# Transformer block with three gated attention branches and a squared-ReLU MLP

A Trainium2 kernel in Tile, and a series of changes to it. Each change is traced through the code, then its result is given.

The kernel builds a list `steps`, and each step streams one weight block through the four-slot `raw` ring, splits it into `hi` and `lo` F32R parts on ScalarE and VectorE, and runs its matmuls into PSUM. A main loop over the steps runs `pre`, one `advance()` of the queued generators in `tasks`, the `post` of the step before as `late()`, a `fetch` three steps ahead, and then the step's own `mm`. The generators carry most of the first two norms and of the compressed-key work, the attention and the token-to-feature transposes in slices between the matmul steps, and `drain` finishes a named generator before its result is read. Large activations share six slots of tag `big`, and attention and MLP scratch share the tags of pool `att`. `tc.manual_schedule()` is entered, and semaphores come from the tracked accesses of each tile.

## The inputs

The reference program's inputs, by name, type and shape:

~~~text
x: float32 [1, 256, 2048]
w_in: float32 [1, 2048, 11800]
cmp_pos: float32 [1, 2, 32, 128]
cmp_w1: float32 [1, 2, 4096, 256]
cmp_w2: float32 [1, 2, 256, 128]
swa_sinks: float32 [1, 8]
w_branch: float32 [1, 3, 1024, 2048]
w_out: float32 [1, 2048, 2048]
w_mlp_in: float32 [1, 2048, 8192]
w_mlp_out: float32 [1, 8192, 2048]
norm_mix: float32 [1, 2048]
norm_mlp: float32 [1, 2048]
norm_final: float32 [2048]
rel_bias: float32 [32, 24]
~~~

## The kernel

This version passes the check below.

~~~python
from contextlib import ExitStack
import concourse.bass as bass
import concourse.tile as tile
from concourse import mybir
from concourse._compat import with_exitstack
from concourse.masks import make_identity
F32 = mybir.dt.float32
F32R = mybir.dt.float32r
AF = mybir.ActivationFunctionType
OP = mybir.AluOpType
AX = mybir.AxisListType
S = 256
D = 2048
KT = D // 128
FF = 8192
NEG = -1e30
TINY = 1e-30
EPS = 1e-6
SCALE = 128.0 ** -0.5
NB = 383
AHEAD = 3
RAWS = 4
AQ, AKC, AVC, AKS, AVS, AKW, AVW = 0, 1024, 1280, 1536, 1792, 2048, 2304
BQ, BK, BV = 2584, 3608, 3864
CQ, CK, CV = 4120, 5144, 5400
GATE = 5656
@with_exitstack
def hybrid_block(ctx: ExitStack, tc: tile.TileContext, x, w_in, cmp_pos, cmp_w1, cmp_w2, swa_sinks,
                 w_branch, w_out, w_mlp_in, w_mlp_out, norm_mix, norm_mlp, norm_final, rel_bias,
                 onehot, rmask, cmask, out):
    nc = tc.nc
    big = ctx.enter_context(tc.tile_pool(name="big", bufs=6))
    ring = ctx.enter_context(tc.tile_pool(name="ring", bufs=4))
    cst = ctx.enter_context(tc.tile_pool(name="cst", bufs=1))
    att = ctx.enter_context(tc.tile_pool(name="att", bufs=1))
    psum = ctx.enter_context(tc.tile_pool(name="psum", bufs=2, space=bass.MemoryType.PSUM))
    dram = ctx.enter_context(tc.tile_pool(name="dram", bufs=1, space=bass.MemoryType.DRAM))
    ctx.enter_context(tc.manual_schedule())
    def bigt(shape, dt, name):
        return big.tile(shape, dt, name=name, tag="big")
    def bank(name="bank"):
        return psum.tile([128, 512], F32, name=name, tag="at")
    def obank(name="obank"):
        return psum.tile([128, 512], F32, name=name, tag="o")
    def pair(name="pair"):
        return psum.tile([128, 2, 512], F32, name=name, tag="mm")
    steps = []
    tasks = []
    def add(src, a, b, mm, pre=None, post=None):
        steps.append((src, a, b, mm, pre, post))
    loaded = {}
    def load(j):
        src, a, b = steps[j][:3]
        loaded[j] = ring.tile([128, a, b], F32, name="raw", tag="raw", bufs=RAWS)
        nc.sync.dma_start(loaded[j], src)
    def fetch(j):
        if j not in loaded:
            load(j)
        raw = loaded.pop(j)
        a, b = steps[j][1:3]
        hi = ring.tile([128, a, b], F32R, name="hi", tag="hi")
        lo = ring.tile([128, a, b], F32R, name="lo", tag="lo")
        nc.scalar.activation(hi, raw, AF.Copy)
        nc.vector.tensor_tensor(lo, raw, hi.bitcast(F32), op=OP.subtract)
        return hi, lo
    def advance():
        while tasks:
            try:
                next(tasks[0][1])
                return
            except StopIteration:
                tasks.pop(0)
    def drain(name):
        while any(t[0] == name for t in tasks):
            advance()
    xt = bigt([128, 2, D], F32, "xt")
    def load_x(c0, c1):
        nc.sync.dma_start(xt[:, :, c0:c1], x[0, :, c0:c1].rearrange("(t p) d -> p t d", p=128))
    ident = cst.tile([128, 128], F32, name="ident")
    make_identity(nc, ident)
    mix_rows = att.tile([16, 128], F32, name="mix_rows", tag="Lc")
    nc.scalar.dma_start(mix_rows, norm_mix[0].rearrange("(a b) -> a b", b=128))
    rows = att.tile([80, 128], F32, name="rows", tag="P1l")
    nc.gpsimd.dma_start(rows[0:16, :], norm_mlp[0].rearrange("(a b) -> a b", b=128))
    nc.gpsimd.dma_start(rows[16:80, :], cmp_pos[0].rearrange("a l d -> (a l) d"))
    warm = cst.tile([128, 1], F32, name="warm")
    nc.vector.memset(warm, 0.0)
    nc.scalar.activation(warm, warm, AF.Exp)
    rb = cst.tile([32, 24], F32, name="rb")
    nc.gpsimd.dma_start(rb, rel_bias)
    oh = att.tile([32, NB], F32, name="oh", tag="P0")
    nc.gpsimd.dma_start(oh, onehot)
    rm = att.tile([24, NB], F32, name="rm", tag="hu")
    nc.gpsimd.dma_start(rm, rmask)
    cm = cst.tile([128, 2, 16], F32, name="cm")
    nc.gpsimd.dma_start(cm, cmask)
    sink = cst.tile([128, 8], F32, name="sink")
    nc.gpsimd.dma_start(sink, swa_sinks.to_broadcast([128, 8]))
    w2 = att.tile([128, 2, 2, 128], F32, name="w2", tag="P1")
    nc.gpsimd.dma_start(w2, cmp_w2[0].rearrange("s (a p) d -> p s a d", p=128))
    nhalf = cst.tile([128, 2], F32, name="nhalf")
    nc.vector.memset(nhalf, -0.5)
    ones = att.tile([128, 128], F32, name="ones", tag="Lc")
    nc.vector.memset(ones, 1.0)
    hm = cst.tile([128, 4], F32, name="hm")
    nc.vector.tensor_reduce(hm, ident.rearrange("p (h c) -> p h c", h=4), axis=AX.X, op=OP.add)
    part = cst.tile([128, 2, 4], F32, name="part")
    rs = cst.tile([128, 2], F32, name="rs")
    rsh = cst.tile([128, 2], F32, name="rsh")
    rbc = cst.tile([128, 256], F32, name="rbc")
    gains = cst.tile([128, 96], F32, name="gains")
    HT = [bigt([128, 8, 512], F32R, f"HT{i}") for i in range(2)]
    def split_scaled(tiles, k, src, g0):
        d = [tiles[(k + a) // 8][:, (k + a) % 8] for a in range(2)]
        g = [gains[:, g0 + k + a:g0 + k + a + 1] for a in range(2)]
        for a in range(2):
            nc.scalar.activation(d[a][:, 0:256], src[:, a], AF.Copy, scale=g[a])
        for a in range(2):
            nc.vector.scalar_tensor_tensor(d[a][:, 256:512], src[:, a], g[a], d[a][:, 0:256].bitcast(F32),
                                           op0=OP.mult, op1=OP.subtract)
    def gain_columns(src, c0, n):
        pc = obank("pc")
        nc.tensor.transpose(pc[:, 0:n], src, ident[0:n, 0:n])
        nc.vector.tensor_copy(gains[:, c0:c0 + n], pc[:, 0:n])
    def x_block(i):
        b = bank("xT").rearrange("p (a q) -> p a q", a=2)
        for a in range(2):
            k = 2 * i + a
            for tt in range(2):
                nc.tensor.transpose(b[:, a, tt * 128:(tt + 1) * 128], xt[:, tt, k * 128:(k + 1) * 128], ident)
        split_scaled(HT, 2 * i, b, 0)
    def first_norm():
        for _ in range(8):
            yield
        for c in range(4):
            for tt in range(2):
                squares(xt, tt, c)
            yield
        nc.vector.tensor_reduce(rs, part, axis=AX.X, op=OP.add)
        nc.vector.tensor_scalar(rs, rs, 1.0 / D, EPS, op0=OP.mult, op1=OP.add)
        nc.gpsimd.tensor_tensor(rs, rs, nhalf, op=OP.pow)
        nc.vector.tensor_scalar(rsh, rs, 0.5, None, op0=OP.mult)
        diag = att.tile([128, 2, 128], F32, name="diag", tag="L0")
        for tt in range(2):
            nc.vector.tensor_scalar(diag[:, tt], ident, rs[:, tt:tt + 1], None, op0=OP.mult)
        yield
        pr = obank("pr")
        nc.tensor.matmul(pr[:, 0:256], ones, diag.rearrange("p t q -> p (t q)"), start=True, stop=True)
        nc.vector.tensor_copy(rbc, pr[:, 0:256])
        yield
        gain_columns(rows, 16, 80)
    def bias_rows():
        pr = obank("pr")
        nc.tensor.matmul(pr[0:24, 0:NB], rb, oh, start=True, stop=True)
        nc.vector.tensor_tensor(rm, pr[0:24, 0:NB], rm, op=OP.add)
        yield
        nc.gpsimd.dma_start(scr[:, :, 0:NB], rm[:, None, :].to_broadcast([24, RB, NB]))
        load_master(0, 0)
        yield
    RB = 16
    scr = dram.tile([24, RB, 384], F32, name="scr")
    masters = {}
    def load_master(m, g):
        t = att.tile([128, 4, 256], F32, name="master")
        for a in range(128 // RB):
            nc.gpsimd.dma_start(
                t[a * RB:(a + 1) * RB],
                bass.AP(tensor=scr.tensor, offset=scr.offset + (m * 8 + g * 4) * RB * 384 + 127 - a * RB,
                        ap=[[383, RB], [RB * 384, 4], [1, 256]]))
        masters[m, g] = t
    def dmajor(w, c0, rhs, evac, kts=KT, pre=None, cuts=(0, 4, 8, 12, 16)):
        st = {}
        for k0, k1 in zip(cuts, cuts[1:]):
            src = w[k0 * 128:k1 * 128, c0:c0 + 256].rearrange("(k p) c -> p k c", p=128)
            def mm(hi, lo, k0=k0, k1=k1):
                if k0 == 0:
                    st["ps"] = pair()
                ps = st["ps"]
                for k in range(k1 - k0):
                    kt = k0 + k
                    r = rhs(kt)
                    for c in range(2):
                        cs = slice(c * 128, (c + 1) * 128)
                        if kt:
                            nc.tensor.matmul(ps[:, c, 0:256], lo[:, k, cs], r[:, 0:256],
                                             start=False, stop=False)
                        nc.tensor.matmul(ps[:, c, :], hi[:, k, cs], r, start=kt == 0, stop=kt == kts - 1)
                        if not kt:
                            nc.tensor.matmul(ps[:, c, 0:256], lo[:, k, cs], r[:, 0:256],
                                             start=False, stop=False)
            add(src, k1 - k0, 256, mm, pre if k0 == 0 else None,
                (lambda: evac(st["ps"])) if k1 == kts else None)
    def tmajor(w, c0, n, lhs, evac, kts=KT, kc=2, pre=None):
        st = {}
        for k0 in range(0, kts, kc):
            src = w[k0 * 128:(k0 + kc) * 128, c0:c0 + n].rearrange("(k p) c -> p k c", p=128)
            def mm(hi, lo, k0=k0):
                if k0 == 0:
                    st["ps"] = pair()
                ps = st["ps"]
                for k in range(kc):
                    kt = k0 + k
                    l = lhs(kt)
                    for tt in range(2):
                        o = ps[:, tt, 0:n]
                        lh = l[:, tt * 128:(tt + 1) * 128]
                        ll = l[:, 256 + tt * 128:256 + (tt + 1) * 128]
                        nc.tensor.matmul(o, lh, hi[:, k], start=kt == 0, stop=False)
                        nc.tensor.matmul(o, lh, lo[:, k], start=False, stop=False)
                        nc.tensor.matmul(o, ll, hi[:, k], start=False, stop=kt == kts - 1)
            add(src, kc, n, mm, pre if k0 == 0 else None,
                (lambda: evac(st["ps"])) if k0 + kc == kts else None)
    def hT(kt):
        return HT[kt // 8][:, kt % 8]
    def by_column(dst):
        nc.vector.tensor_tensor(dst, dst, rbc[:, None, :].to_broadcast([128, 2, 256]), op=OP.mult)
    def evac_d(dst, scaled=True):
        def f(ps):
            if scaled:
                drain("N")
            t = att.tile([128, 2, 256], F32, name="half")
            nc.scalar.activation(t, ps[:, :, 256:512], AF.Copy)
            nc.vector.tensor_tensor(dst, ps[:, :, 0:256], t, op=OP.add)
            if scaled:
                by_column(dst)
        return f
    def by_row(dst, ps, c0, n, func, scale):
        for tt in range(2):
            nc.scalar.activation(dst[:, tt], ps[:, tt, c0:c0 + n], func, scale=scale[:, tt:tt + 1])
    w = w_in[0]
    qT, kT, vt = {}, {}, {}
    def proj_q(m, c0, g):
        def pre():
            if g == 0:
                qT[m] = att.tile([128, 8, 256], F32, name="qT", bufs=2)
        def ev(ps):
            evac_d(qT[m][:, 2 * g:2 * g + 2])(ps)
        dmajor(w, c0 + g * 256, hT, ev, pre=pre)
    def proj_k(key, c0, scaled=True, **kw):
        def ev(ps):
            kT[key] = att.tile([128, 2, 256], F32, name="kv", tag="kv", bufs=4)
            evac_d(kT[key], scaled)(ps)
        dmajor(w, c0, hT, ev, **kw)
    def store_v(key, ps):
        v = vt[key] = att.tile([128, 2, 2, 256], F32R, name="vt", bufs=3)
        for tt in range(2):
            nc.scalar.activation(v[:, 0, tt], ps[:, tt, 0:256], AF.Copy, scale=rs[:, tt:tt + 1])
        for tt in range(2):
            nc.vector.scalar_tensor_tensor(v[:, 1, tt], ps[:, tt, 0:256], rs[:, tt:tt + 1],
                                           v[:, 0, tt].bitcast(F32), op0=OP.mult, op1=OP.subtract)
    def proj_v(key, c0):
        def ev(ps):
            store_v(key, ps)
        tmajor(w, c0, 256, hT, ev, kc=4)
    agate = cst.tile([128, 2, 24], F32, name="agate")
    def proj_vw():
        def ev(ps):
            store_v("w", ps)
            by_row(agate, ps, 256, 24, AF.Tanh, rsh)
            nc.vector.tensor_scalar(agate, agate, 1.0, 0.5, op0=OP.add, op1=OP.mult)
            tasks.append(("A", attn_a(0)))
            tasks.append(("A", attn_a(1)))
        tmajor(w, AVW, 280, hT, ev, kc=2)
    XF = {}
    craw = {}
    cps = {}
    kcT = cst.tile([128, 2, 32], F32, name="kcT")
    nc.vector.memset(kcT, 0.0)
    vcr = cst.tile([128, 2, 128], F32, name="vcr")
    fold = cst.tile([128, 32], F32, name="fold")
    nc.vector.tensor_reduce(fold, ident.rearrange("p (j c) -> p c j", j=4), axis=AX.X, op=OP.add)
    def build_blocks(s, key):
        if s == 0:
            XF["t"] = att.tile([128, 2, 32, 32], F32, name="xf", tag="qT", bufs=2)
            nc.vector.memset(XF["t"][:, :, :, 30:32], 0.0)
        xf = XF["t"][:, s]
        k = kT[key]
        by_column(k)
        for a in range(2):
            p = gains[:, 32 + s * 32 + a * 16:32 + s * 32 + (a + 1) * 16]
            for v in range(2):
                nc.vector.tensor_tensor(
                    xf[:, a * 16:(a + 1) * 16, v * 15:(v + 1) * 15],
                    k[:, v, a * 16:a * 16 + 240].rearrange("p (c b) -> p b c", b=16),
                    p[:, :, None].to_broadcast([128, 16, 15]), op=OP.add)
            yield
        yield
    def load_cmp(n):
        i, q = divmod(n, 4)
        if q == 0:
            craw[i] = bigt([128, 16, 256], F32, "craw")
        r0 = ((i % 2) * 16 + q * 4) * 128
        nc.sync.dma_start(craw[i][:, q * 4:(q + 1) * 4],
                          cmp_w1[0, i // 2, r0:r0 + 512, :].rearrange("(k p) c -> p k c", p=128))
    def compress(i):
        s, h = divmod(i, 2)
        if h == 0:
            drain("X%d" % s)
            cps[s] = obank("cps")
        ps = cps[s]
        for q in range(4):
            for j in range(4):
                nc.tensor.matmul(ps[j * 32:(j + 1) * 32, 0:256], XF["t"][:, s, h * 16 + q * 4 + j],
                                 craw[i][:, q * 4 + j], start=h == 0 and q == 0, stop=h == 1 and q == 3,
                                 skip_group_check=True)
        if h == 1:
            tasks.append(("C%d" % s, finish(s, ps)))
    def finish(s, ps):
        yield
        cs = att.tile([128, 256], F32, name="cs", tag="Lc")
        nc.vector.tensor_copy(cs, ps[:, 0:256])
        yield
        yield
        pt = bank("cT")
        u = pt[:, 0:60].rearrange("p (a c) -> p a c", a=2)
        for a in range(2):
            nc.tensor.matmul(u[:, a], cs[:, a * 128:(a + 1) * 128], fold[:, 0:30], start=True, stop=True)
        yield
        uu = att.tile([128, 2, 30], F32, name="uu")
        v = att.tile([128, 2, 30], F32, name="uv")
        nc.vector.tensor_copy(uu, u)
        nc.vector.tensor_tensor(v, uu, uu, op=OP.mult)
        nc.vector.tensor_tensor(v, v, uu, op=OP.mult)
        nc.vector.scalar_tensor_tensor(v, v, 0.044715, uu, op0=OP.mult, op1=OP.add)
        yield
        nc.scalar.activation(v, v, AF.Tanh, scale=0.7978845608028654)
        nc.vector.scalar_tensor_tensor(v, v, 1.0, uu, op0=OP.add, op1=OP.mult)
        if s == 0:
            nc.vector.tensor_scalar(uu, v, 0.5, None, op0=OP.mult)
            yield
            pk = bank("kc")
            for a in range(2):
                nc.tensor.matmul(pk[:, 0:30], w2[:, 0, a], uu[:, a], start=a == 0, stop=a == 1)
            yield
            nc.vector.tensor_copy(kcT[:, :, 0:15], pk[:, 0:30].rearrange("p (g c) -> p g c", g=2))
        else:
            gr = att.tile([128, 2, 2, 4, 32], F32, name="gr", tag="L1")
            nc.vector.memset(gr, 0.0)
            for a in range(2):
                for g in range(2):
                    nc.vector.tensor_scalar(gr[:, a, g, :, 0:15],
                                            v[:, a, None, g * 15:(g + 1) * 15].to_broadcast([128, 4, 15]),
                                            0.5, None, op0=OP.mult)
            yield
            pk = bank("vc")
            for g in range(2):
                for a in range(2):
                    nc.tensor.matmul(pk[:, g * 128:(g + 1) * 128], gr[:, a, g].rearrange("p h c -> p (h c)"),
                                     w2[:, 1, a], start=a == 0, stop=a == 1)
            yield
            nc.vector.tensor_copy(vcr, pk[:, 0:256].rearrange("p (g d) -> p g d", g=2))
        yield
    oT = {}
    def new_o(m):
        if m not in oT:
            oT[m] = bigt([128, 8, 512], F32R, "oT")
    def core(m, g, q, k, v, o, first, last, gate):
        M = masters[m, g]
        h0 = 4 * g
        qp = att.tile([128, 2, 4, 128], F32R, name="qp", tag="P0")
        kp = att.tile([128, 2, 256], F32R, name="kp", tag="P1")
        for p, src in ((kp, k[:, g]), (qp, q[:, h0:h0 + 4, 128:256])):
            nc.scalar.activation(p[:, 0], src, AF.Copy)
            nc.vector.tensor_tensor(p[:, 1], src, p[:, 0].bitcast(F32), op=OP.subtract)
        yield
        passes = ((0, 0), (0, 1), (1, 0))
        L1 = att.tile([128, 4, 256], F32, name="L1", tag="L1")
        L0 = att.tile([128, 4, 128], F32, name="L0", tag="L0")
        sb = []
        for i in range(2):
            b = bank("s1").rearrange("p (h k) -> p h k", h=2)
            for h in range(2):
                for n, (a, c) in enumerate(passes):
                    nc.tensor.matmul(b[:, h], qp[:, a, 2 * i + h], kp[:, c], start=n == 0, stop=n == 2)
            sb.append(b)
        yield
        for i in range(2):
            nc.vector.scalar_tensor_tensor(L1[:, 2 * i:2 * i + 2], sb[i], SCALE,
                                           M[:, 2 * i:2 * i + 2], op0=OP.mult, op1=OP.add)
        b = bank("s0").rearrange("p (h k) -> p h k", h=4)
        for h in range(4):
            nc.tensor.matmul(b[:, h], q[:, h0 + h, 0:128], k[:, g, 0:128], start=True, stop=True)
        yield
        nc.vector.scalar_tensor_tensor(L0, b, SCALE, M[:, :, 128:256], op0=OP.mult, op1=OP.add)
        if g == 0 and last:
            load_master(m, 1)
        nm = att.tile([128, 2, 4], F32, name="nm", bufs=2)
        nc.vector.tensor_reduce(nm[:, 1], L1, axis=AX.X, op=OP.max, negate=True)
        nc.vector.tensor_reduce(nm[:, 0], L0, axis=AX.X, op=OP.max, negate=True)
        sk = None
        if m == 1:
            sk = sink[:, None, h0:h0 + 4].to_broadcast([128, 2, 4])
            nc.vector.scalar_tensor_tensor(nm, sk, -1.0, nm, op0=OP.mult, op1=OP.min)
        yield
        sm = att.tile([128, 2, 4], F32, name="sm", bufs=2)
        for h in range(4):
            nc.scalar.activation(L1[:, h], L1[:, h], AF.Exp, bias=nm[:, 1, h:h + 1], accum_out=sm[:, 1, h:h + 1])
        yield
        for h in range(4):
            nc.scalar.activation(L0[:, h], L0[:, h], AF.Exp, bias=nm[:, 0, h:h + 1], accum_out=sm[:, 0, h:h + 1])
        if m == 1:
            es = att.tile([128, 2, 4], F32, name="es")
            nc.vector.tensor_tensor(es, nm, sk, op=OP.add)
            nc.scalar.activation(es, es, AF.Exp)
            nc.vector.tensor_tensor(sm, sm, es, op=OP.add)
        nc.vector.tensor_scalar(sm, sm, TINY, None, op0=OP.max)
        nc.vector.reciprocal(sm, sm)
        if gate is not None:
            nc.vector.tensor_tensor(sm, sm, gate, op=OP.mult)
        yield
        for h in range(4):
            nc.vector.tensor_scalar(L1[:, h], L1[:, h], sm[:, 1, h:h + 1], None, op0=OP.mult)
        for h in range(4):
            nc.vector.tensor_scalar(L0[:, h], L0[:, h], sm[:, 0, h:h + 1], None, op0=OP.mult)
        yield
        tb = []
        for i in range(2):
            b = bank("pt").rearrange("p (h k) -> p h k", h=4)
            for h in range(4):
                nc.tensor.transpose(b[:, h], L1[:, h, i * 128:(i + 1) * 128], ident)
            tb.append(b)
        yield
        P0 = [att.tile([128, 4, 256], F32R, name="P0", tag=t) for t in ("P0", "L1")]
        P1 = [att.tile([128, 4, 128], F32R, name="P1", tag=t) for t in ("P1", "P1l")]
        def parts_of(p, cs, src):
            nc.scalar.activation(p[0][:, :, cs], src, AF.Copy)
            nc.vector.tensor_tensor(p[1][:, :, cs], src, p[0][:, :, cs].bitcast(F32), op=OP.subtract)
        parts_of(P0, slice(128, 256), tb[0])
        parts_of(P1, slice(0, 128), tb[1])
        yield
        b = bank("pt").rearrange("p (h k) -> p h k", h=4)
        for h in range(4):
            nc.tensor.transpose(b[:, h], L0[:, h], ident)
        yield
        parts_of(P0, slice(0, 128), b)
        yield
        for i in range(2):
            ob = o[i].rearrange("p (h t) -> p h t", h=2)
            hs = slice(2 * i, 2 * i + 2)
            for n, (a, c) in enumerate(passes):
                nc.tensor.matmul(ob, v[:, a, 0, g * 128:(g + 1) * 128], P0[c][:, hs],
                                 start=first and n == 0, stop=False, skip_group_check=True)
            for n, (a, c) in enumerate(passes):
                nc.tensor.matmul(ob[:, :, 128:256], v[:, a, 1, g * 128:(g + 1) * 128], P1[c][:, hs],
                                 start=False, stop=last and n == 2, skip_group_check=True)
        yield
    def store_o(m, g, o):
        new_o(m)
        for i in range(2):
            ob = o[i].rearrange("p (h t) -> p h t", h=2)
            dst = oT[m][:, 4 * g + 2 * i:4 * g + 2 * i + 2]
            nc.scalar.activation(dst[:, :, 0:256], ob, AF.Copy)
            nc.vector.tensor_tensor(dst[:, :, 256:512], ob, dst[:, :, 0:256].bitcast(F32), op=OP.subtract)
    def attn(m, g, q, k, v):
        o = [obank(), obank()]
        yield from core(m, g, q, k, v, o, True, True, None)
        store_o(m, g, o)
        yield
    def attn_a(g):
        q, M, h0 = qT[0], masters[0, g], 4 * g
        gate = agate.rearrange("p t (h b) -> p t h b", b=3)
        o = [obank(), obank()]
        bt = bank("sct")[:, 0:256]
        for h in range(4):
            nc.tensor.matmul(bt[h * 32:(h + 1) * 32], kcT[:, g], q[:, h0 + h], start=True, stop=True)
        Lc = att.tile([128, 2, 4, 32], F32, name="Lc", tag="Lc")
        nc.gpsimd.memset(Lc, NEG)
        yield
        LT = att.tile([128, 256], F32, name="LT", tag="P0")
        nc.scalar.activation(LT, bt, AF.Copy)
        yield
        b = bank("sc")[:, 0:256]
        for t in range(2):
            nc.tensor.transpose(b[:, t * 128:(t + 1) * 128], LT[:, t * 128:(t + 1) * 128], ident)
        b = b.rearrange("p (t h c) -> p t h c", t=2, h=4)
        yield
        nc.vector.scalar_tensor_tensor(Lc[:, 1, :, 0:15], b[:, 1, :, 0:15], SCALE,
                                       M[:, :, 31:256:16], op0=OP.mult, op1=OP.add)
        nc.vector.scalar_tensor_tensor(Lc[:, 0, :, 0:7], b[:, 0, :, 0:7], SCALE,
                                       M[:, :, 159:256:16], op0=OP.mult, op1=OP.add)
        nm = att.tile([128, 2, 4], F32, name="nm", bufs=2)
        sm = att.tile([128, 2, 4], F32, name="sm", bufs=2)
        nc.vector.tensor_reduce(nm, Lc, axis=AX.X, op=OP.max)
        yield
        Lv = Lc.rearrange("p t h c -> p (t h) c")
        nc.vector.tensor_tensor(Lv, Lv, nm.rearrange("p t h -> p (t h)")[:, :, None].to_broadcast([128, 8, 32]),
                                op=OP.subtract)
        nc.scalar.activation(Lc, Lc, AF.Exp)
        yield
        for t in range(2):
            nc.vector.tensor_tensor(Lc[:, t, :, 0:16], Lc[:, t, :, 0:16],
                                    cm[:, t, None, :].to_broadcast([128, 4, 16]), op=OP.mult)
        nc.vector.memset(Lv[:, :, 16:32], 0.0)
        nc.vector.tensor_reduce(sm, Lc, axis=AX.X, op=OP.add)
        nc.vector.tensor_scalar(sm, sm, TINY, None, op0=OP.max)
        nc.vector.reciprocal(sm, sm)
        nc.vector.tensor_tensor(sm, sm, gate[:, :, h0:h0 + 4, 0], op=OP.mult)
        nc.vector.tensor_tensor(Lv, Lv, sm.rearrange("p t h -> p (t h)")[:, :, None].to_broadcast([128, 8, 32]),
                                op=OP.mult)
        yield
        b2 = bank("pc")
        for t in range(2):
            nc.tensor.transpose(b2[:, t * 128:(t + 1) * 128], Lc[:, t].rearrange("p h c -> p (h c)"), ident)
        yield
        Pc = att.tile([128, 4, 256], F32, name="Pc", tag="P0")
        for h in range(4):
            nc.scalar.activation(Pc[:, h], b2[:, 0:256], AF.Copy, scale=hm[:, h:h + 1])
        yield
        yield
        for i in range(2):
            nc.tensor.matmul(o[i].rearrange("p (h t) -> p h t", h=2), vcr[:, g], Pc[:, 2 * i:2 * i + 2],
                             start=True, stop=False, skip_group_check=True)
        yield
        yield from core(0, g, q, kT["s"], vt["s"], o, False, False, gate[:, :, h0:h0 + 4, 1])
        yield from core(0, g, q, kT["w"], vt["w"], o, False, True, gate[:, :, h0:h0 + 4, 2])
        store_o(0, g, o)
        yield
    gt = {}
    def gates(m):
        for c in range(4):
            def pre(c=c):
                if c == 0:
                    gt[m] = bigt([128, 2, D], F32, "gt")
            def ev(ps, c=c):
                by_row(gt[m][:, :, c * 512:(c + 1) * 512], ps, 0, 512, AF.Tanh, rsh)
            tmajor(w, GATE + m * D + c * 512, 512, hT, ev, pre=pre)
    mH = []
    def branch(m):
        for c in range(4):
            cs = slice(c * 512, (c + 1) * 512)
            def pre():
                drain("ABC"[m])
            def ev(ps, c=c, cs=cs):
                g = gt[m][:, :, cs]
                nc.vector.scalar_tensor_tensor(g, g, 1.0, ps, op0=OP.add, op1=OP.mult)
                if m:
                    a = gt[0][:, :, cs]
                    nc.vector.tensor_tensor(a, a, g, op=OP.add)
                if m == 2:
                    tasks.append(("M", to_dmajor(gt[0], c, mH, None)))
            tmajor(w_branch[0, m], c * 512, 512, lambda kt: oT[m][:, kt], ev, kts=8, pre=pre)
    def to_dmajor(src, c, dst, gain0):
        if not dst:
            dst += [bigt([128, 8, 512], F32R, "dmaj") for _ in range(2)]
        for i in range(2):
            b = bank("tm").rearrange("p (a t) -> p a t", a=2)
            for a in range(2):
                k = c * 4 + i * 2 + a
                for tt in range(2):
                    nc.tensor.transpose(b[:, a, tt * 128:(tt + 1) * 128],
                                        src[:, tt, k * 128:(k + 1) * 128], ident)
            k = c * 4 + i * 2
            if gain0 is None:
                d = dst[k // 8][:, k % 8:k % 8 + 2]
                nc.scalar.activation(d[:, :, 0:256], b, AF.Copy)
                nc.vector.tensor_tensor(d[:, :, 256:512], b, d[:, :, 0:256].bitcast(F32), op=OP.subtract)
            else:
                split_scaled(dst, k, b, gain0)
            yield
    acc = {}
    H2 = []
    def out_proj():
        def reload_x():
            acc["x"] = bigt([128, 2, D], F32, "acc")
            for tt in range(2):
                nc.sync.dma_start(acc["x"][:, tt], x[0, tt * 128:(tt + 1) * 128, :])
        for c in range(4):
            cs = slice(c * 512, (c + 1) * 512)
            def pre(c=c):
                if c == 0:
                    reload_x()
            def ev(ps, c=c, cs=cs):
                a = acc["x"][:, :, cs]
                nc.vector.scalar_tensor_tensor(a, ps, 0.5, a, op0=OP.mult, op1=OP.add)
                for tt in range(2):
                    squares(acc["x"], tt, c)
                tasks.append(("H", to_dmajor(acc["x"], c, H2, 16)))
                if c == 3:
                    tasks.append(("R", second_norm()))
            tmajor(w_out[0], c * 512, 512, lambda kt: mH[kt // 8][:, kt % 8], ev, pre=pre)
    def squares(src, tt, c, n=1):
        j = att.tile([128, n * 512], F32, name="junk", tag="L1" if n == 2 else "half")
        nc.scalar.activation(j, src[:, tt, c * 512:(c + n) * 512], AF.Square,
                             accum_out=part[:, tt, c:c + 1])
        if n == 2:
            nc.vector.memset(part[:, tt, c + 1:c + 2], 0.0)
    r2 = cst.tile([128, 2], F32, name="r2")
    def second_norm():
        nc.vector.tensor_reduce(r2, part, axis=AX.X, op=OP.add)
        nc.vector.tensor_scalar(r2, r2, 1.0 / D, EPS, op0=OP.mult, op1=OP.add)
        nc.vector.reciprocal(r2, r2)
        yield
    hid = {}
    parts = [(4 * i, 4) for i in range(7)] + [(28, 3), (31, 1)]
    def mlp_in(p):
        for g in range(parts[p][1]):
            def ev(ps, g=g):
                if g == 0:
                    hid[p] = bigt([128, 8, 512], F32R, "hid")
                t = att.tile([128, 2, 256], F32, name="half")
                u = att.tile([128, 2, 256], F32, name="hu", tag="hu")
                d = hid[p][:, 2 * g:2 * g + 2]
                nc.scalar.activation(t, ps[:, :, 256:512], AF.Copy)
                nc.vector.tensor_tensor(u, ps[:, :, 0:256], t, op=OP.add)
                nc.vector.scalar_tensor_tensor(u, u, 0.0, u, op0=OP.max, op1=OP.mult)
                nc.scalar.activation(d[:, :, 0:256], u, AF.Copy)
                nc.vector.tensor_tensor(d[:, :, 256:512], u, d[:, :, 0:256].bitcast(F32), op=OP.subtract)
            dmajor(w_mlp_in[0], (parts[p][0] + g) * 256, lambda kt: H2[kt // 8][:, kt % 8], ev)
    def mlp_out(p):
        for c in range(4):
            cs = slice(c * 512, (c + 1) * 512)
            def ev(ps, c=c, cs=cs):
                for tt in range(2):
                    a = acc["x"][:, tt, cs]
                    nc.vector.scalar_tensor_tensor(a, ps[:, tt], r2[:, tt:tt + 1], a, op0=OP.mult, op1=OP.add)
            tmajor(w_mlp_out[0, parts[p][0] * 256:sum(parts[p]) * 256], c * 512, 512,
                   lambda kt: hid[p][:, kt], ev, kts=2 * parts[p][1])
    fin = {}
    def mlp_last(p):
        keep = []
        r0 = parts[p][0] * 256
        def products(o, tt, c):
            hi, lo = keep[c]
            for k in range(2):
                lh = hid[p][:, k, tt * 128:(tt + 1) * 128]
                ll = hid[p][:, k, 256 + tt * 128:256 + (tt + 1) * 128]
                nc.tensor.matmul(o, lh, hi[:, k], start=k == 0, stop=False)
                nc.tensor.matmul(o, lh, lo[:, k], start=False, stop=False)
                nc.tensor.matmul(o, ll, hi[:, k], start=False, stop=k == 1)
        def add_to(o, tt, c0, c1):
            a = acc["x"][:, tt, c0 * 512:c1 * 512]
            nc.vector.scalar_tensor_tensor(a, o, r2[:, tt:tt + 1], a, op0=OP.mult, op1=OP.add)
            squares(acc["x"], tt, c0, c1 - c0)
        def second_token_tile():
            bs = [bank(), bank(), obank(), obank()]
            for c in range(4):
                products(bs[c], 1, c)
            for c in range(4):
                add_to(bs[c], 1, c, c + 1)
                if c:
                    times_gain(c - 1)
                if c == 0:
                    last_norm(0)
            times_gain(3)
            last_norm(1)
        def times_gain(c):
            cs = slice(c * 512, (c + 1) * 512)
            nc.vector.tensor_tensor(fin["o"][:, 1, cs], acc["x"][:, 1, cs], fin["g"][:, cs], op=OP.mult)
        st = {}
        for c in range(4):
            def mm(hi, lo, c=c):
                keep.append((hi, lo))
                if c % 2 == 0:
                    st["ps"] = pair()
                products(st["ps"][:, c % 2], 0, c)
                if c % 2:
                    add_to(st["ps"].rearrange("p a b -> p (a b)"), 0, c - 1, c + 1)
                    cs = slice((c - 1) * 512, (c + 1) * 512)
                    nc.gpsimd.tensor_tensor(fin["o"][:, 0, cs], acc["x"][:, 0, cs], fin["g"][:, cs], op=OP.mult)
                if c == 3:
                    second_token_tile()
            add(w_mlp_out[0, r0:r0 + 256, c * 512:(c + 1) * 512].rearrange("(k p) c -> p k c", p=128), 2, 512, mm)
    def load_nf():
        fin["g"] = bigt([128, D], F32, "nf")
        fin["o"] = bigt([128, 2, D], F32, "fin")
        nc.gpsimd.dma_start(fin["g"], norm_final.rearrange("(o d) -> o d", o=1).to_broadcast([128, D]))
    def last_norm(tt):
        s = rs[:, tt:tt + 1]
        o, a, g = fin["o"][:, tt], acc["x"][:, tt], fin["g"]
        nc.vector.tensor_reduce(s, part[:, tt], axis=AX.X, op=OP.add)
        nc.vector.tensor_scalar(s, s, 1.0 / D, EPS, op0=OP.mult, op1=OP.add)
        nc.gpsimd.tensor_tensor(s, s, nhalf[:, tt:tt + 1], op=OP.pow)
        rows = out[0, tt * 128:(tt + 1) * 128]
        if tt == 0:
            nc.scalar.activation(o[:, 0:1024], o[:, 0:1024], AF.Copy, scale=s)
            nc.sync.dma_start(rows[:, 0:1024], o[:, 0:1024])
            nc.gpsimd.tensor_tensor(o[:, 1024:2048], o[:, 1024:2048], s.to_broadcast([128, 1024]), op=OP.mult)
            nc.sync.dma_start(rows[:, 1024:2048], o[:, 1024:2048])
        else:
            nc.vector.tensor_scalar(o[:, 0:640], o[:, 0:640], s, None, op0=OP.mult)
            nc.sync.dma_start(rows[:, 0:640], o[:, 0:640])
            nc.scalar.activation(o[:, 1280:2048], o[:, 1280:2048], AF.Copy, scale=s)
            nc.vector.tensor_scalar(o[:, 640:1280], o[:, 640:1280], s, None, op0=OP.mult)
            nc.scalar.dma_start(rows[:, 1280:2048], o[:, 1280:2048])
            nc.sync.dma_start(rows[:, 640:1280], o[:, 640:1280])
    def job(f, *a, **kw):
        n = len(steps)
        f(*a, **kw)
        r = steps[n:]
        del steps[n:]
        return r
    def after(step, f):
        g = step[5]
        return step[:5] + ((lambda: (g() if g else None, f())),)
    def before(step, f):
        g = step[4]
        return step[:4] + ((lambda: (f(), g() if g else None)),) + step[5:]
    def mix(a, b):
        n = max(len(a), len(b))
        r = []
        for i in range(n):
            r += a[i:i + 1] + b[i:i + 1]
        return r
    cuts = (0, 2, 4, 8, 12, 16)
    c0, c1 = job(proj_k, "c", AKC, False, cuts=cuts), job(proj_k, "cv", AVC, False, cuts=cuts)
    c0[-1] = after(c0[-1], lambda: tasks.append(("X0", build_blocks(0, "c"))))
    c1[-1] = after(c1[-1], lambda: tasks.append(("X1", build_blocks(1, "cv"))))
    steps += mix(c0, c1)
    for i, j in enumerate((1, 2, 4, 5, 6, 7)):
        steps[j] = before(steps[j], lambda i=i: x_block(i + 2))
    proj_k("s", AKS)
    for g in range(4):
        proj_q(0, AQ, g)
    proj_v("s", AVS)
    proj_k("w", AKW)
    n = len(steps)
    proj_vw()
    for i in range(16):
        j = 9 + 2 * i
        steps[j] = before(steps[j], lambda i=i: load_cmp(i))
        if i % 4 == 3:
            steps[j + 3] = before(steps[j + 3], lambda i=i: compress(i // 4))
    steps[n - 4] = before(steps[n - 4], lambda: tasks.append(("P", bias_rows())))
    proj_k("b", BK)
    proj_v("b", BV)
    for g in range(4):
        proj_q(1, BQ, g)
    gates(0)
    g1 = job(gates, 1)
    steps += g1[:16]
    def start_attn(m, key):
        drain("ABC"[m - 1])
        load_master(m, 0)
        for g in range(2):
            tasks.append(("ABC"[m], attn(m, g, qT[m], kT[key], vt[key])))
    br = job(branch, 0)
    steps += [before(br[0], lambda: start_attn(1, "b"))] + br[1:]
    proj_k("c2", CK)
    proj_v("c2", CV)
    for g in range(4):
        proj_q(2, CQ, g)
    steps += g1[16:]
    br = job(branch, 1)
    steps += [before(br[0], lambda: start_attn(2, "c2"))] + br[1:]
    gates(2)
    branch(2)
    n = len(steps)
    out_proj()
    steps[n + 6] = before(steps[n + 6], lambda: drain("M"))
    n = len(steps)
    mlp_in(0)
    steps[n + 3] = before(steps[n + 3], lambda: drain("H"))
    for p in range(1, len(parts)):
        mlp_in(p)
        mlp_out(p - 1)
    n = len(steps)
    mlp_last(len(parts) - 1)
    steps[n - 4] = before(steps[n - 4], load_nf)
    ready = {}
    load_x(0, 256)
    load(0)
    load_x(256, 512)
    load(1)
    load_x(512, 1024)
    load(2)
    load(3)
    load_x(1024, 1536)
    load_x(1536, 2048)
    gain_columns(mix_rows, 0, 16)
    x_block(0)
    ready[0] = fetch(0)
    ready[1] = fetch(1)
    x_block(1)
    ready[2] = fetch(2)
    tasks.append(("N", first_norm()))
    late = None
    for j in range(len(steps)):
        _, _, _, mm, pre, post = steps[j]
        if pre:
            pre()
        advance()
        if late:
            late()
        for i in range(j + AHEAD, min(j + RAWS - 1, len(steps))):
            if i not in loaded and i not in ready:
                load(i)
        if j + AHEAD < len(steps):
            ready[j + AHEAD] = fetch(j + AHEAD)
        mm(*ready.pop(j))
        late = post
_INS = ['x', 'w_in', 'cmp_pos', 'cmp_w1', 'cmp_w2', 'swa_sinks', 'w_branch', 'w_out', 'w_mlp_in', 'w_mlp_out',
        'norm_mix', 'norm_mlp', 'norm_final', 'rel_bias']
def _constants():
    import math
    import numpy as np
    dist = 255 - np.arange(NB)
    n = np.maximum(dist, 0)
    ratio = np.log(np.maximum(n, 1).astype(np.float32) / 16) / math.log(128 / 16)
    bucket = np.where(n < 16, n, np.minimum(16 + (ratio * 16).astype(np.int32), 31))
    onehot = ((bucket[None, :] == np.arange(32)[:, None]) & (dist >= 0)[None, :]).astype(np.float32)
    rmask = np.where(dist < 0, NEG, 0.0)[None, :].repeat(24, 0)
    rmask[8:16, dist >= 128] = NEG
    t = np.arange(128)[:, None, None] + 128 * np.arange(2)[None, :, None]
    c = np.arange(16)[None, None, :]
    cmask = ((t >= 16 * c + 31) & (c < 15)).astype(np.float32)
    return {"onehot": onehot, "rmask": rmask.astype(np.float32), "cmask": cmask}
def kernel(**inputs):
    import numpy as np
    import concourse.bacc as bacc
    from concourse.bass_utils import run_bass_kernel_spmd
    nc = bacc.Bacc("TRN2", target_bir_lowering=False, num_devices=1)
    arrays, args = {}, []
    named = [(n, np.ascontiguousarray(inputs[n])) for n in _INS] + list(_constants().items())
    for name, a in named:
        arrays[f"in_{name}_dram"] = a
        args.append(nc.dram_tensor(f"in_{name}_dram", a.shape, mybir.dt.from_np(a.dtype), kind="ExternalInput").ap())
    args.append(nc.dram_tensor("out_0_dram", (1, S, D), F32, kind="ExternalOutput").ap())
    with tile.TileContext(nc) as tc:
        hybrid_block(tc, *args)
    r = run_bass_kernel_spmd(nc, [arrays], core_ids=[0])
    return r.results[0]["out_0_dram"]
~~~

## The check

Each version is built for the chip and then run in the instruction-level simulator with its race detector on. The run must end, and the outputs must be finite and agree with the reference within bounds. A version can fail by a data race (a PSUM bank conflict among them), a semaphore race, a deadlock, NaN or inf, wrong values, a read of memory that it has not written, or a refusal by the build. The simulator fills memory that was never written with NaN and refuses most reads of bytes that still belong to an earlier tile. Tile gives a tile its slot at its first write; tiles of one tag take their slots in the order in which the code first writes them, while other ready work may be reordered; a deadlock over slots is found when the kernel is built.

## Change 1, to the kernel above

~~~diff
--- before.py
+++ after.py
@@ -591,21 +591,38 @@
         nc.vector.reciprocal(r2, r2)
         yield
     hid = {}
-    parts = [(4 * i, 4) for i in range(7)] + [(28, 3), (31, 1)]
+    parts = [(8 * i, 8) for i in range(7)] + [(56, 6)]
+    def transposed(p, u, per_step):
+        t = att.tile([128, 8, 256], F32, name="t", tag="qT", bufs=2)
+        n = 0
+        for tt in range(2):
+            for i in range(4):
+                rows = u[32 * i:32 * i + 32, tt].rearrange("p (k j c) -> p k j c", j=4, c=32)
+                for j in range(4):
+                    at = tt * 128 + 32 * i
+                    nc.vector.transpose(t[32 * j:32 * j + 32, :, at:at + 32], rows[:, :, j])
+                    n += 1
+                    if n % per_step == 0:
+                        yield
+        yield
+        for k in (0, 4):
+            v = t[:, k:k + 4]
+            nc.vector.tensor_tensor(v, v, v, op=OP.mult)
+            nc.scalar.activation(hid[p][:, k:k + 4, 0:256], v, AF.Copy)
+            nc.vector.tensor_tensor(hid[p][:, k:k + 4, 256:512], v, hid[p][:, k:k + 4, 0:256].bitcast(F32),
+                                    op=OP.subtract)
+            yield
     def mlp_in(p):
-        for g in range(parts[p][1]):
-            def ev(ps, g=g):
-                if g == 0:
+        st = {}
+        for c in range(2):
+            def ev(ps, c=c):
+                if c == 0:
                     hid[p] = bigt([128, 8, 512], F32R, "hid")
-                t = att.tile([128, 2, 256], F32, name="half")
-                u = att.tile([128, 2, 256], F32, name="hu", tag="hu")
-                d = hid[p][:, 2 * g:2 * g + 2]
-                nc.scalar.activation(t, ps[:, :, 256:512], AF.Copy)
-                nc.vector.tensor_tensor(u, ps[:, :, 0:256], t, op=OP.add)
-                nc.vector.scalar_tensor_tensor(u, u, 0.0, u, op0=OP.max, op1=OP.mult)
-                nc.scalar.activation(d[:, :, 0:256], u, AF.Copy)
-                nc.vector.tensor_tensor(d[:, :, 256:512], u, d[:, :, 0:256].bitcast(F32), op=OP.subtract)
-            dmajor(w_mlp_in[0], (parts[p][0] + g) * 256, lambda kt: H2[kt // 8][:, kt % 8], ev)
+                    st["u"] = att.tile([128, 2, 1024], F32, name="u", tag="qT", bufs=2)
+                nc.scalar.activation(st["u"][:, :, c * 512:(c + 1) * 512], ps, AF.Relu)
+                if c:
+                    tasks.append(("T%d" % p, transposed(p, st["u"], (4, 2, 2, 2, 2, 2, 2, 3)[p])))
+            tmajor(w_mlp_in[0], p * 1024 + c * 512, 512, lambda kt: H2[kt // 8][:, kt % 8], ev)
     def mlp_out(p):
         for c in range(4):
             cs = slice(c * 512, (c + 1) * 512)
@@ -613,17 +630,19 @@
                 for tt in range(2):
                     a = acc["x"][:, tt, cs]
                     nc.vector.scalar_tensor_tensor(a, ps[:, tt], r2[:, tt:tt + 1], a, op0=OP.mult, op1=OP.add)
-            tmajor(w_mlp_out[0, parts[p][0] * 256:sum(parts[p]) * 256], c * 512, 512,
-                   lambda kt: hid[p][:, kt], ev, kts=2 * parts[p][1])
+            def pre():
+                drain("T%d" % p)
+            tmajor(w_mlp_out[0, parts[p][0] * 128:sum(parts[p]) * 128], c * 512, 512,
+                   lambda kt: hid[p][:, kt], ev, kts=parts[p][1], pre=pre)
     fin = {}
-    def mlp_last(p):
+    def mlp_last(p, k0):
         keep = []
-        r0 = parts[p][0] * 256
+        r0 = (8 * p + k0) * 128
         def products(o, tt, c):
             hi, lo = keep[c]
             for k in range(2):
-                lh = hid[p][:, k, tt * 128:(tt + 1) * 128]
-                ll = hid[p][:, k, 256 + tt * 128:256 + (tt + 1) * 128]
+                lh = hid[p][:, k0 + k, tt * 128:(tt + 1) * 128]
+                ll = hid[p][:, k0 + k, 256 + tt * 128:256 + (tt + 1) * 128]
                 nc.tensor.matmul(o, lh, hi[:, k], start=k == 0, stop=False)
                 nc.tensor.matmul(o, lh, lo[:, k], start=False, stop=False)
                 nc.tensor.matmul(o, ll, hi[:, k], start=False, stop=k == 1)
@@ -749,12 +768,13 @@
     steps[n + 6] = before(steps[n + 6], lambda: drain("M"))
     n = len(steps)
     mlp_in(0)
-    steps[n + 3] = before(steps[n + 3], lambda: drain("H"))
+    steps[n + 6] = before(steps[n + 6], lambda: drain("H"))
     for p in range(1, len(parts)):
         mlp_in(p)
         mlp_out(p - 1)
+    mlp_out(7)
     n = len(steps)
-    mlp_last(len(parts) - 1)
+    mlp_last(7, 6)
     steps[n - 4] = before(steps[n - 4], load_nf)
     ready = {}
     load_x(0, 256)
~~~

The change computes the MLP hidden layer token-major with a Relu, transposes it by 32×32 blocks on VectorE into `hid`, and regroups `parts`, `mlp_out` and `mlp_last`. Two things are to be checked: whether `transposed` has issued every read of one `u` before the next `u` needs its slot in tag `qT`, and whether each `hid` k-tile meets its own rows of `w_mlp_out` exactly once.

Let step 0 be the first step of `mlp_in(0)`. Each `tmajor` there has 16 / 2 = 8 steps, and its `ev` runs as `late()` one step after the last, behind that step's `advance()`. `T0` is queued in step 16, and the second `u` is first written in step 24. Steps 17 to 24 give eight advances of four transposes, so all 32 reads of the first `u` precede that Relu. Parts 1 to 6 have `mlp_out` in between and get 24 advances of two, 48 against 32. `t` of part 0 is last read in step 27, and the next `t` starts in step 33. Two slots of `qT` suffice.

Column `k * 128 + 32 * j + c` of `u` lands on partition `32 * j + c` of k-tile `k`, since VectorE transposes 32×32 blocks separately (the Trainium skill, "VectorE: DVE Perf Modes"). Parts 0 to 6 pair eight k-tiles each with rows from `8 * i * 128`. `mlp_out(7)` pairs tiles 0 to 5 with rows 7168 to 7935, and `mlp_last(7, 6)` pairs tiles 6 and 7 with rows 7936 to 8191. That is 56 + 6 + 2 = 64 tiles, each once.

Verdict: it passes the check.

Result: the version passed the check.

## Change 2, on top of change 1

~~~diff
--- before.py
+++ after.py
@@ -621,7 +621,7 @@
                     st["u"] = att.tile([128, 2, 1024], F32, name="u", tag="qT", bufs=2)
                 nc.scalar.activation(st["u"][:, :, c * 512:(c + 1) * 512], ps, AF.Relu)
                 if c:
-                    tasks.append(("T%d" % p, transposed(p, st["u"], (4, 2, 2, 2, 2, 2, 2, 3)[p])))
+                    tasks.append(("T%d" % p, transposed(p, st["u"], 3 if p in (0, 7) else 2)))
             tmajor(w_mlp_in[0], p * 1024 + c * 512, 512, lambda kt: H2[kt // 8][:, kt % 8], ev)
     def mlp_out(p):
         for c in range(4):
@@ -768,7 +768,7 @@
     steps[n + 6] = before(steps[n + 6], lambda: drain("M"))
     n = len(steps)
     mlp_in(0)
-    steps[n + 6] = before(steps[n + 6], lambda: drain("H"))
+    steps[n + 3] = before(steps[n + 3], lambda: drain("H"))
     for p in range(1, len(parts)):
         mlp_in(p)
         mlp_out(p - 1)
~~~

The change sets `per_step` of `transposed` to 3 for the first and last part and 2 otherwise, and moves `drain("H")` from the seventh to the fourth step of `mlp_in(0)`. Two things are to be checked: whether all transposes that read the first `u` are issued before the second `u` is first written, and whether `drain("H")` comes after the last `to_dmajor` task is queued.

Let step 0 be the first step of `mlp_in(0)`. `T0` is queued in the `late()` of step 16, and the second `u` is first written in the `late()` of step 24. The eight advances of steps 17 to 24 issue 8 × 3 = 24 transposes. Eight more, for `tt` 1 and `i` 2 and 3, follow from step 25.

Both slots of `qT` are held: the first `u` and `t` still wait for those eight. The new Relu on ScalarE needs a slot. Under `tc.manual_schedule()` each engine is taken here to keep code order, and the Trainium skill ("PSUM — Partial Sum Buffer") calls the ScalarE and VectorE queues strict FIFO. Step 24's `fetch` puts its Copy into `hi` behind the Relu. VectorE's subtract into `lo` needs that `hi`, and the eight transposes stand behind the subtract. The circle is closed. Four unread `raw` tiles then fill their ring, so the loads stop too.

The last `to_dmajor` is queued in the `late()` of step 0 and advanced in steps 1 and 2, so `drain("H")` in step 3 comes after it. That place holds, but the slot wait never ends.

Verdict: it deadlocks.

Result: the version deadlocked.

~~~text
DeadlockException: Deadlock detected!
Tile u_7376 (needed by I-7377, InstActivation from kernel.py::622) is waiting for a slot of tag 'qT' of pool 'att' (bufs=2); all of that tag's slots are held by t_7224, u_7057.
Tile raw_7462 (needed by I-7463, InstDMACopy from kernel.py::55) is waiting for a slot of tag 'raw' (without tag= or offset=, a tile's tag is its name) of pool 'ring' (bufs=4); all of that tag's slots are held by raw_7378, raw_7400, raw_7421, raw_7441.
If the tiles on a line above must be live at the same time, raise bufs= for their tag or give some of them another tag.
  line 838, in kernel: with tile.TileContext(nc) as tc:
~~~

## Change 3, on top of change 1

~~~diff
--- before.py
+++ after.py
@@ -617,11 +617,12 @@
         for c in range(2):
             def ev(ps, c=c):
                 if c == 0:
+                    drain("T%d" % (p - 1))
                     hid[p] = bigt([128, 8, 512], F32R, "hid")
                     st["u"] = att.tile([128, 2, 1024], F32, name="u", tag="qT", bufs=2)
                 nc.scalar.activation(st["u"][:, :, c * 512:(c + 1) * 512], ps, AF.Relu)
                 if c:
-                    tasks.append(("T%d" % p, transposed(p, st["u"], (4, 2, 2, 2, 2, 2, 2, 3)[p])))
+                    tasks.append(("T%d" % p, transposed(p, st["u"], 3 if p in (0, 7) else 2)))
             tmajor(w_mlp_in[0], p * 1024 + c * 512, 512, lambda kt: H2[kt // 8][:, kt % 8], ev)
     def mlp_out(p):
         for c in range(4):
~~~

The change drains the previous part's transpose task before `hid[p]` and `u` are allocated, and sets `per_step` to 3 for the first and last part. Two things are to be checked: whether every read of the previous `u` is issued before the new `u` needs a slot of tag `qT`, and whether `transposed(p)` has written all of `hid[p]` before `mlp_out(p)` reads it.

Let step 0 be the first step of `mlp_in(0)`. `T0` is queued in step 16, and steps 17 to 24 advance it eight times, which issues 24 of its 32 transposes. In the `late()` of step 24 the second part's `ev` first calls `drain("T%d" % (p - 1))`. That issues the last eight transposes in three advances, the halves `k` 0 and 4 in two more, and ends the generator. Only then comes the Relu into the new `u`. Every access to the old `u` and to `t` stands ahead of it, and none of them needs the new tile, so a slot of `qT` comes free. Parts 1 to 6 need 19 advances and have 24.

`T%d` of part `p` is queued one step after the last step of `mlp_in(p)`. `mlp_out(p)` starts 16 steps later for parts 0 and 7, and 32 steps later for the rest. Its `pre` calls `drain("T%d" % p)` before the first `mm`. A finished task has passed `k` 0 and 4, each writing four k-tiles in columns 0:256 and 256:512, so all eight are written before any matmul reads them.

Verdict: it passes the check.

Result: the version passed the check.

## Change 4, on top of change 1

~~~diff
--- before.py
+++ after.py
@@ -617,6 +617,7 @@
         for c in range(2):
             def ev(ps, c=c):
                 if c == 0:
+                    drain("T%d" % (p - 1))
                     hid[p] = bigt([128, 8, 512], F32R, "hid")
                     st["u"] = att.tile([128, 2, 1024], F32, name="u", tag="qT", bufs=2)
                 nc.scalar.activation(st["u"][:, :, c * 512:(c + 1) * 512], ps, AF.Relu)
@@ -641,8 +642,8 @@
         def products(o, tt, c):
             hi, lo = keep[c]
             for k in range(2):
-                lh = hid[p][:, k0 + k, tt * 128:(tt + 1) * 128]
-                ll = hid[p][:, k0 + k, 256 + tt * 128:256 + (tt + 1) * 128]
+                lh = hid[p][:, k, tt * 128:(tt + 1) * 128]
+                ll = hid[p][:, k, 256 + tt * 128:256 + (tt + 1) * 128]
                 nc.tensor.matmul(o, lh, hi[:, k], start=k == 0, stop=False)
                 nc.tensor.matmul(o, lh, lo[:, k], start=False, stop=False)
                 nc.tensor.matmul(o, ll, hi[:, k], start=False, stop=k == 1)
~~~

The change drains the previous part's transpose task before `hid[p]` and `u` are allocated, and indexes `hid[p]` by `k` in `products` of `mlp_last`. Two things are to be checked: whether the previous `u` has no reads left to issue when the new `u` takes its slot, and whether the `hid[p]` k-tiles in `products` belong to the weight rows that start at `r0`.

Let step 0 be the first step of `mlp_in(0)`. `T0` is queued in step 16, and eight advances of four transposes issue all 32 by step 24. The `ev` of that step then drains the rest of the task, the halves `k` 0 and 4, before the Relu into the new `u`. Parts 1 to 6 need 19 advances and have 24, so there the drain finds nothing. No read of an old `u` is left, and two slots of `qT` are enough.

The call is `mlp_last(7, 6)`, so `r0 = (8 * p + k0) * 128` is 7936 and the weight blocks hold rows 7936 to 8191. `transposed` puts hidden unit 7168 + 128 `k` + partition into k-tile `k`, so these rows belong to tiles 6 and 7. `products` now takes `hid[p][:, k, ...]` for `k` 0 and 1, units 7168 to 7423.

`mlp_out(7)` already multiplied tiles 0 to 5 by their own rows. Tiles 0 and 1 are thus added again against foreign rows, and tiles 6 and 7 enter no product. Shapes fit and all bytes are written, so the run ends with finite, wrong sums in every column of `acc["x"]`.

Verdict: it gives wrong values.

Result: the version gave wrong values.

~~~text
output 0 (1, 256, 2048): relative error 2.290e-01 (under 2e-2 is asked for); farthest at (0, 50, 934): -9.80782413482666 for -19.6038761138916
~~~

## Change 5, on top of change 3

~~~diff
--- before.py
+++ after.py
@@ -617,10 +617,10 @@
         for c in range(2):
             def ev(ps, c=c):
                 if c == 0:
-                    drain("T%d" % (p - 1))
                     hid[p] = bigt([128, 8, 512], F32R, "hid")
                     st["u"] = att.tile([128, 2, 1024], F32, name="u", tag="qT", bufs=2)
-                nc.scalar.activation(st["u"][:, :, c * 512:(c + 1) * 512], ps, AF.Relu)
+                nc.vector.scalar_tensor_tensor(st["u"][:, :, c * 512:(c + 1) * 512], ps, 0.0, ps,
+                                               op0=OP.max, op1=OP.mult)
                 if c:
                     tasks.append(("T%d" % p, transposed(p, st["u"], 3 if p in (0, 7) else 2)))
             tmajor(w_mlp_in[0], p * 1024 + c * 512, 512, lambda kt: H2[kt // 8][:, kt % 8], ev)
~~~

The change removes the drain from `ev` and replaces its Relu with a VectorE max-and-multiply on `ps`. Two things are to be checked: whether every transpose reading the old `u` is issued before the next `u` needs its slot in tag `qT`, and whether the value made from `ps` as both inputs, after the multiply in `transposed`, is the rectified value squared once.

`T0` is queued in step 16, counted from the first step of `mlp_in(0)`, and eight advances of three issue 24 of 32 transposes by step 24. There the second `u` is first written, now on VectorE, ahead of the remaining eight on the same engine. The old `u` and `t` hold both slots of `qT`, so without the drain this wait could not end.

`max(ps, 0)` times `ps` is already the rectified value squared. `transposed` still runs `nc.vector.tensor_tensor(v, v, v, op=OP.mult)`, so `hid` would receive the fourth power. That is a second fault.

A third one is met before both. `ps` comes from `pair()`, which allocates in pool `psum` with `space=bass.MemoryType.PSUM`, and the new instruction names it as both tensor inputs. The Trainium skill ("PSUM — Partial Sum Buffer") allows a VectorE instruction at most one tensor input from PSUM; `evac_d` obeys this by copying one half to SBUF first. The operands alone show the breach. The first `ev`, `c` 0 of `mlp_in(0)`, issues the instruction in step 8, before the second `u` asks for a slot and before any value exists. The build refuses it.

Verdict: the build refuses it.

Result: the version was refused by the build.

~~~text
AssertionError: scalar_tensor_tensor: in0 and in1 cannot both be in PSUM; an instruction reads at most one non-scalar input from PSUM (copy one to SBUF first)
  line 840, in kernel: hybrid_block(tc, *args)
  line 804, in hybrid_block: late()
  line 212, in <lambda>: (lambda: evac(st["ps"])) if k0 + kc == kts else None)
  line 622, in ev: nc.vector.scalar_tensor_tensor(st["u"][:, :, c * 512:(c + 1) * 512], ps, 0.0, ps,
~~~
